# A change to a kernel

A Trainium2 kernel in raw Bass. Each change is traced through the code before it is run; then its result is given, and at the end why.

## The inputs

From the reference program:

~~~python
D_MODEL = 1024
BATCH = 1
SEQ = 1024
DEPTH = 1
DEC_BATCH = 8
DEC_SEQ = 8
PAST_LEN = 4096
PAGE_SIZE = 128
GLA_HEADS = 4
GLA_DV = D_MODEL // (2 * GLA_HEADS)
GLA_DK = GLA_DV // 2
GLA_GATE_RANK = 16
GLA_GATE_NORMALIZER = 16.0
GLA_CHUNK = 64
DIFF_HEADS = 4
DIFF_DV = D_MODEL // (2 * DIFF_HEADS)
DIFF_DH = DIFF_DV // 2
ROPE_THETA = 10000.0
Q_BLOCK = 128
_FF_RAW = -(-8 * D_MODEL // 3)
D_FF = -(-_FF_RAW // 256) * 256
PLE_DIM = 256
EPS = 1e-6
GLA_WIDTH = GLA_HEADS * GLA_DV
DIFF_WIDTH = DIFF_HEADS * DIFF_DV
MIX_WIDTH = GLA_WIDTH + DIFF_WIDTH
IN_SIZES = (GLA_HEADS * GLA_DK, GLA_HEADS * GLA_DK, GLA_WIDTH, GLA_WIDTH, GLA_GATE_RANK,
            DIFF_HEADS * 2 * DIFF_DH, DIFF_HEADS * 2 * DIFF_DH, DIFF_WIDTH)
IN_WIDTH = sum(IN_SIZES)
kernel_name = 'hybrid_gla_diffattn_step'
F32 = jnp.float32
_drawn_inputs = setup_inputs
def setup_inputs(seed: int = 0) -> dict:
    key = jax.random.key(seed)
    ks = iter(jax.random.split(key, 40))
    n_pages = PAST_LEN // PAGE_SIZE
    n_pool = (DEC_BATCH * n_pages * 5) // 4
    def nrm(shape, scale):
        return jax.random.normal(next(ks), shape, F32) * scale
    def gain(shape):
        return 1.0 + 0.05 * jax.random.normal(next(ks), shape, F32)
    perm = jax.random.permutation(next(ks), n_pool)
    page_table = perm[:DEC_BATCH * n_pages].reshape(DEC_BATCH, n_pages).astype(jnp.int32)
    return {
        'x_prompt': nrm((BATCH, SEQ, D_MODEL), 1.0),
        'x_sample': nrm((DEC_BATCH, DEC_SEQ, D_MODEL), 1.0),
        'p_prompt': nrm((DEPTH, BATCH, SEQ, PLE_DIM), 1.0),
        'p_sample': nrm((DEPTH, DEC_BATCH, DEC_SEQ, PLE_DIM), 1.0),
        'cache_k': nrm((DEPTH, n_pool, PAGE_SIZE, DIFF_HEADS, 2, DIFF_DH), 1.0),
        'cache_v': nrm((DEPTH, n_pool, PAGE_SIZE, DIFF_HEADS, DIFF_DV), 1.0),
        'state_gla': nrm((DEPTH, DEC_BATCH, GLA_HEADS, GLA_DK, GLA_DV), 1.0),
        'page_table': page_table,
        'attn_norm_g': gain((DEPTH, D_MODEL)),
        'w_in': nrm((DEPTH, D_MODEL, IN_WIDTH), D_MODEL ** -0.5),
        'w_gk2': nrm((DEPTH, GLA_GATE_RANK, GLA_HEADS * GLA_DK), GLA_GATE_RANK ** -0.5),
        'b_gk': nrm((DEPTH, GLA_HEADS * GLA_DK), 0.1),
        'q_norm_g': gain((DEPTH, DIFF_DH)),
        'k_norm_g': gain((DEPTH, DIFF_DH)),
        'lam_params': nrm((DEPTH, 4, DIFF_DH), 0.1),
        'gla_norm_g': gain((DEPTH, GLA_DV)),
        'diff_norm_g': gain((DEPTH, DIFF_DV)),
        'w_out': nrm((DEPTH, MIX_WIDTH, D_MODEL), MIX_WIDTH ** -0.5),
        'ffn_norm_g': gain((DEPTH, D_MODEL)),
        'w_ffn_gate': nrm((DEPTH, D_MODEL, D_FF), D_MODEL ** -0.5),
        'w_ffn_up': nrm((DEPTH, D_MODEL, D_FF), D_MODEL ** -0.5),
        'w_ffn_down': nrm((DEPTH, D_FF, D_MODEL), D_FF ** -0.5),
        'ple_norm_g': gain((DEPTH, D_MODEL)),
        'w_ple_gate': nrm((DEPTH, D_MODEL, D_MODEL), D_MODEL ** -0.5),
        'w_ple_proj': nrm((DEPTH, PLE_DIM, D_MODEL), PLE_DIM ** -0.5),
    }
def setup_inputs(seed=0):
    import zlib
    import numpy as np
    out = dict(_drawn_inputs(seed))
    spreads = {}
    factors = {'gla_norm_g': 3.152, 'ple_norm_g': 24.559, 'q_norm_g': 3.163, 'diff_norm_g': 3.203}
    for name, (base, spread) in spreads.items():
        noise = np.random.default_rng([zlib.crc32(name.encode()), seed]).standard_normal(out[name].shape)
        drawn = base * np.exp(spread * noise) if base else spread * noise
        out[name] = __import__('jax').numpy.asarray(drawn.astype(out[name].dtype))
    for name, factor in factors.items():
        out[name] = (out[name] * factor).astype(out[name].dtype)
    return out
~~~

## The kernel

This version passes the check below. Parts that the changes do not touch are left out, as marked.

~~~python
import math
from contextlib import ExitStack
import numpy as np
import concourse.bass as bass
from concourse import mybir
F32 = mybir.dt.float32
F32R = mybir.dt.float32r
I32 = mybir.dt.int32
ALU = mybir.AluOpType
ACT = mybir.ActivationFunctionType
AX = mybir.AxisListType
P = 128
D = 1024
NP = 1024
DB, DS = 8, 8
NS = DB * DS
# ... lines 17 to 26 left out
POOL = DB * NPG * 5 // 4
EPS = 1e-6
CHUNKS = [(0, 512), (512, 512), (NP, NS)]
TT = NP // P + 1
# ... lines 31 to 37 left out
for _name, _n in (("ident", P), ("tri", P), ("neg", 3 * P), ("pair", P), ("ones", P), ("past", 120), ("seq", NS),
                  ("row_seq", DB), ("merge", 32), ("sub0", 1), ("sub1", 1)):
# ... lines 40 to 481 left out
def gla_memory(m):
# ... lines 483 to 498 left out
    m.qblk, o = m.at("gla_qblk", o, [P, H, DB, NS])
# ... lines 500 to 504 left out
    m.s0, o = m.at("gla_s0", o, [P, 2, DB, DV])
    m.dec, o = m.at("gla_dec", o, [P, 2, 16])
    m.blk, o = m.at("gla_blk", o, [P, DB, NS])
    m.vblk, o = m.at("gla_vblk", o, [NS, 2, DB, DV])
# ... lines 509 to 514 left out
def gla(nc, io, m, ps, scr, sems):
# ... lines 516 to 537 left out
    with nc.Block() as block:
# ... lines 539 to 567 left out
        def _(gp):
# ... lines 569 to 575 left out
            for b in range(DB):
# ... lines 577 to 599 left out
        def _(act):
# ... lines 601 to 620 left out
            for pr in range(2):
# ... lines 622 to 625 left out
                act.activation(m.dec[:, pr, 8:8 + DB], m.b[:, pr, NP + DS - 1:NP + NS:DS], ACT.Exp
# ... lines 627 to 664 left out
        def _(pe):
# ... lines 666 to 732 left out
            for h in range(H):
                out = o_bank(0)[0:NS, h * DV:h * DV + DV]
                pe.matmul(out, m.atms[:, h, :], m.gvs[:, h * DV:h * DV + DV], start=True, stop=False)
                for b in range(DB):
                    ins = pe.matmul(out, m.qblk[:, h, b, :], m.s0[:, h // 2, b, :], start=False, stop=b == DB - 1)
# ... lines 738 to 758 left out
        def _(dve):
# ... lines 760 to 771 left out
            for pr in range(2):
# ... lines 773 to 786 left out
                dve.tensor_tensor(m.dq[:, pr, NP:NP + NS].rearrange("p (c n) -> p c n", n=DS), v,
                                  v[:, :, DS // 2 - 1:DS // 2].broadcast_to([P, DB, DS]), ALU.subtract
# ... lines 789 to 827 left out
            for pr in range(2):
                v = m.b[:, pr, NP:NP + NS].rearrange("p (c n) -> p c n", n=DS)
                dve.tensor_tensor(m.t2[:, pr, 0:NS].rearrange("p (c n) -> p c n", n=DS),
                                  v[:, :, DS - 1:DS].broadcast_to([P, DB, DS]), v, ALU.subtract
# ... lines 832 to 847 left out
            dve.wait_ge(s["blk_set"], 1 + DB)
            for h in range(H):
                r = slice(DK * (h % 2), DK * (h % 2) + DK)
                pr = h // 2
                dve.tensor_tensor(m.qblk[r, h], m.blk[r], m.t1[r, pr:pr + 1, 2 * NS:3 * NS].broadcast_to([DK, DB, NS]),
# ... lines 853 to 858 left out
                                  ).then_inc(s["s_masked"], 1)
            dve.wait_ge(s["v_loaded"], 32)
            def spread_v(h):
                dve.tensor_tensor(m.vblk[:, h % 2], m.gvs[:, h * DV:h * DV + DV].unsqueeze(1).broadcast_to([NS, DB, DV]),
                                  const(m, "row_seq")[0:NS].unsqueeze(2).broadcast_to([NS, DB, DV]), ALU.mult
                                  ).then_inc(s["s_vblk"], 1)
            spread_v(0)
            spread_v(1)
            dve.wait_ge(s["og_psq"], 1)
            dve.tensor_reduce(m.og_ss[:, 0:TT - 1, :].rearrange("p j h -> p (j h)"),
                              squares(0).rearrange("p (g v) -> p g v", v=DV), AX.X, ALU.add).then_inc(s["og_ss"], 1)
            dve.wait_ge(s["s_o"], 1)
            for pr in range(2):
                dve.tensor_tensor(m.s0[:, pr], m.s0[:, pr],
                                  m.dec[:, pr, 8:8 + DB].unsqueeze(2).broadcast_to([P, DB, DV]), ALU.mult
                                  ).then_inc(s["s_scaled"], 1)
            dve.wait_ge(s["s_scaled"], 2)
            for h in range(H):
                r = slice(DK * (h % 2), DK * (h % 2) + DK)
                pr = h // 2
                dve.wait_ge(s["s_state"], h + 1)
                dve.tensor_tensor(m.s0[r, pr], m.s0[r, pr],
                                  dense[1][r, 0:2, :].rearrange("p a (b v) -> p (a b) v", v=DV), ALU.add
                                  ).then_inc(s["s_added"], 1)
                if h + 2 < H:
                    spread_v(h + 2)
            dve.wait_ge(s["s_ocopied"], 1)
            last = m.og[0:NS, TT - 1, :]
            dve.tensor_tensor(squares(1), last, last, ALU.mult).then_inc(s["og_sq"], 1)
            dve.wait_ge(s["og_sq"], 1)
            dve.tensor_reduce(m.og_ss[0:NS, TT - 1, :], squares(1).rearrange("p (g v) -> p g v", v=DV), AX.X, ALU.add
                              ).then_inc(s["og_ss"], 1)
            dve.wait_ge(s["og_rstd"], 2)
            v = last.rearrange("p (h v) -> p h v", v=DV)
            dve.tensor_tensor(v, v, m.og_ss[0:NS, TT - 1, :].unsqueeze(2).broadcast_to([NS, H, DV]), ALU.mult
                              ).then_inc(s["og_normed"], 1)
            dve.wait_ge(s["gate_done"], 1)
            for j in range(TT):
                w = tokens_of(j)
                dve.wait_ge(s["o_turned"], j + 1)
                v = m.g[:, gate_of:gate_of + H, j * P:j * P + w]
                dve.tensor_tensor(v, v, misc[j % 2].rearrange("p (h t) -> p h t", t=P)[:, :, 0:w], ALU.mult
                                  ).then_inc(s["o_gated"], 1)
def attention_memory(m):
    o = O_RAW
    m.ap, o = m.at("att_p", o, [P, 2, 2, NP])
    m.wt, o = m.at("att_wt", o, [P, NP])
    ak1, o = m.at("att_k1", o, [P, 2, NP // 2])
    m.pts, o = m.at("dec_pt", o, [P, 2, 4, P])
    m.pg, o = m.at("dec_p", o, [P, 2, 4 * PAGE])
    assert o == O_RB, o
    m.av, o = m.at("att_v", o, [P, TT - 1, H * DV])
    m.vs, o = m.at("dec_new_v", o, [P, H * DV])
    ak0, o = m.at("att_k0", o, [P, 2, NP // 2])
    m.aq, o = m.at("att_q", o, [P, QR, 2, P])
    m.ak = (ak0, ak1)
    m.kr, o = m.at("dec_k", o, [P, KR, 4, H * P])
    m.vr, o = m.at("dec_v", o, [P, VR, 4, H * P])
    m.kts, o = m.at("dec_new_k", o, [P, H, NS])
    m.qs, o = m.at("dec_q", o, [P, H, NS])
    m.ptn, o = m.at("dec_ptn", o, [P, P])
    m.sc, o = m.at("att_small", o, [P, 80])
    m.osc, o = m.at("dec_osc", o, [P, DV])
    m.lamp, o = m.at("lam_prod", o, [P, 2, DK])
    assert o <= O_U + 4 * TB, o
    o = O_U + 8 * TB + 32
    m.ss, o = m.at("dec_s", o, [P, PAST + NS])
    m.kt, o = m.at("dec_kt", o, [P, 2, H, 4 * PAGE])
    m.os, o = m.at("dec_os", o, [32, DB, DV])
    m.lam, o = m.at("lam", o, [P, 4, DK])
    o = O_U + KT * TB + 32 + 38400
    m.a_o, o = m.at("att_o", o, [P, TT, H * DV])
    m.mg = m.small[:, 64:64 + KT]
    m.a_ss, o = m.at("att_o_ss", o, [P, TT, H])
    m.qb, o = m.at("dec_qb", o, [P, 2, H, 32])
    m.pn, o = m.at("dec_pn", o, [P, P])
    m.junk, o = m.at("att_o_sq", o, [P, DV])
    m.table, o = m.at("page_ids", o, [1, DB * NPG], I32)
    assert o <= END, o
KR, VR, QR, PRE = 4, 4, 4, 3
# ... lines 939 to 944 stand in the diff
HALVES = 2 * NU + 3
def blocks_of(n):
    return UNITS[n][1] + 1
def pieces_of(n):
    return 1 if blocks_of(n) <= 4 else 2
def pieces_before(n):
    return sum(pieces_of(k) for k in range(n))
class Ring:
    SLOTS = 3
    def __init__(self):
        self.index, self.emptied, self.owners = {}, {}, []
        count = {"act": 0, "dve": 0}
        def use(key, owner):
            self.index[key] = len(self.owners)
            count[owner] += 1
            self.emptied[key] = count[owner]
            self.owners.append((owner, count[owner]))
        for t in range(STEPS):
            if t < NKV:
                for h in range(H):
                    use(("keys", t, h), "act" if h < 3 else "dve")
            b, last = divmod(t - LAG - NG, NG)
            if last == 0 and 0 <= b < DB:
                use(("merge", b), "act")
            v = t - LAG
            if 0 <= v < NKV:
# ... lines 971 to 977 stand in the diff
        return self.index[key] % self.SLOTS
    def filled(self, key):
        return self.index[key] + 1
    def before(self, key):
        r = self.index[key] - self.SLOTS
        return self.owners[r] if r >= 0 else None
def load_pages(eng, m, cache, ring, slot, sem, n):
    for p in range(4):
        page = eng.value_load(m.table[0:1, 4 * n + p:4 * n + p + 1], min_val=0, max_val=POOL - 1)
        eng.dma_start(ring[:, slot, p:p + 1, :], cache[bass.ds(page, 1)].rearrange("o t f -> t o f")).then_inc(sem, 16)
def load_keys(eng, m, scr, h, part, sem):
    c, r = divmod(part, 2)
    eng.dma_start(m.ak[h % 2][DK * r:DK * r + DK, c, :], scr["kT"][h, r, DK * c:DK * c + DK, :]).then_inc(sem, 16)
def load_queries(eng, m, scr, n, sem):
    h, i = UNITS[n]
    for r in range(2):
        eng.dma_start(m.aq[DK * r:DK * r + DK, n % QR], scr["qT"][h, i]).then_inc(sem, 16)
def attention(nc, io, m, ps, scr, sems):
    names = ("lam_in lam_step scored mask_done max_done neg_max exp_done rcp_done w_done turned wt_copied o_done o_copied "
             "ln_done rstd_done normed")
    s = {n: sems("p3_" + n) for n in names.split()}
    names = ("new_in new_v_in zero_done qb_ready ring_filled ring_act ring_dve s_full s_taken mx negm exp_done "
             "expn_done pv_done final scale_set")
    d = {n: sems("p4_" + n) for n in names.split()}
    k_in = [sems(f"p3_k_in{h}") for h in range(H)]
    q_in = [sems(f"p3_q_in{r}") for r in range(QR)]
    k_page_in = [sems(f"p4_k_in{r}") for r in range(KR)]
    v_page_in = [sems(f"p4_v_in{r}") for r in range(VR)]
    w_out_in = [sems(f"p5_w_in{u}") for u in range(2)]
    os_stored = sems("p4_os_stored")
    w_out_scaled, gain_set = sems("p5_w_scaled"), sems("p5_gain_set")
    ident = const(m, "ident")
    ring = Ring()
    bank = lambda n: ps["all"][:, n, :]
    ring_bank = lambda key: bank(2 + ring.slot(key))
    W_BANK, S_BANK, O_BANK = bank(5), bank(6), bank(7)
    score_banks = ps["all"][:, 0:2, :]
    SC = DK ** -0.5
    mx_p, neg_p, sums, rcp = (m.sc[:, 4 * k:4 * k + 4].rearrange("p (u c) -> p u c", u=2) for k in range(4))
    neg_lam = m.sc[:, 20:21]
    mx, esum, ssum, cs, negm = (m.sc[:, 24:33], m.sc[:, 34:52].rearrange("p (u g) -> p u g", u=2), m.sc[:, 52:54],
                                m.sc[:, 54:56], m.sc[:, 56:58])
    def shown(i):
        return i // 2 + 1
    def score_view(i):
        return score_banks[:, :, 0:shown(i) * P]
    def diagonal(i):
        a = (shown(i) - 1) * P
        return score_banks[:, :, a:a + P]
    def mask(i):
        a, _ = CONST_COLS["neg"]
        a += P if i % 2 == 0 else 0
        return m.consts[:, a:a + 2 * P].rearrange("p (b n) -> p b n", b=2)
    with nc.Block() as block:
        @block.sync
        def _(sp):
            sp.dma_start(m.qs[:, :, :], scr["qS"].rearrange("h p t -> p h t")).then_inc(d["new_in"], 16)
            sp.dma_start(m.kts[:, :, :], scr["kS"].rearrange("h p t -> p h t")).then_inc(d["new_in"], 16)
            sp.dma_start(m.lam[:, :, :], io["lam_params"].broadcast_to([P, 4, DK])).then_inc(s["lam_in"], 16)
            for n in range(PRE, KR):
                load_pages(sp, m, io["cache_k"], m.kr, n, k_page_in[n], n)
            sp.dma_start(m.vs[0:NS, :], io["new_v_sample"]).then_inc(d["new_v_in"], 16)
            first_of = {1: KR, 2: KR + 17, 3: KR + 33}
            for n in range(KR, NKV):
                sp.wait_ge(d["ring_filled"], ring.filled(("keys", n - KR, H - 1)))
                load_pages(sp, m, io["cache_k"], m.kr, n % KR, k_page_in[n % KR], n)
                for h, first in first_of.items():
                    if first <= n < first + 4:
                        if h >= 2 and n == first:
                            sp.wait_ge(s["scored"], 2 * 8 * (h - 1))
                        load_keys(sp, m, scr, h, n - first, k_in[h])
                unit = n // 2 + 1
                if n % 2 == 0 and QR <= unit < NU:
                    sp.wait_ge(s["scored"], 2 * (unit - QR) + 2)
                    load_queries(sp, m, scr, unit, q_in[unit % QR])
            sp.wait_ge(s["o_done"], NU)
            for u in range(2):
                sp.dma_start(m.raw[:, u], io["w_out"].rearrange("o (k p) n -> p (o k) n", p=P)[:, :, u * P:u * P + P]
                             ).then_inc(w_out_in[u], 16)
            sp.wait_ge(d["ring_act"], ring.emptied["merge", DB - 1])
# ... lines 1058 to 1074 left out
        def _(act):
# ... lines 1076 to 1078 left out
            def prompt_exps(k):
                if not 0 <= k < 2 * NU:
                    return
                n, c = divmod(k, 2)
# ... lines 1083 to 1107 left out
            def exps(v):
                b, g = divmod(v, NG)
# ... lines 1110 to 1118 left out
                if g == 0:
                    if b:
                        act.wait_ge(d["ring_filled"], ring.filled(("new_p", b - 1)))
                    act.activation(m.pn[:, 0:NS], m.ss[:, PAST:PAST + NS], ACT.Exp, scale=SC,
                                   bias=negm[:, b % 2:b % 2 + 1], accum_out=esum[:, b % 2, NG:NG + 1]
# ... lines 1124 to 1127 left out
            for t in range(STEPS):
                v = t - LAG
                n, c = divmod(t, 2)
                first_group = 0 <= v < NKV and v % NG == 0
# ... lines 1132 to 1147 left out
                if t >= LAG + NG and (t - LAG - NG) % NG == 0:
                    copy_os((t - LAG - NG) // NG)
# ... lines 1150 to 1157 left out
        def _(pe):
            def prompt_scores(k):
                if k >= 2 * NU:
                    return
                n, c = divmod(k, 2)
                (h, i), u = UNITS[n], UNITS[n][0] % 2
                if n % 8 == 0 and c == 0 and h:
                    pe.wait_ge(k_in[h], 64)
                if c == 0 and n >= QR:
                    pe.wait_ge(q_in[n % QR], 32 * (n // QR))
                if k:
                    pe.wait_ge(s["exp_done"], k)
                for r in range(2):
                    rows = slice(DK * r, DK * r + DK)
                    ins = pe.matmul(score_banks[:, r, 0:shown(i) * P], m.aq[rows, n % QR, c, :],
                                    m.ak[u][rows, c, 0:shown(i) * P], start=True, stop=True)
                ins.then_inc(s["scored"], 1)
# ... lines 1175 to 1200 left out
                key = ("keys", t, h)
                emptied(key)
                for p in range(4):
                    ins = pe.transpose(ring_bank(key)[:, p * P:p * P + P], m.kr[:, t % KR, p, h * P:h * P + P], ident)
                ins.then_inc(d["ring_filled"], 1)
            def score(k):
                b, g = divmod(k, NG)
                pe.wait_ge(d["ring_act"], ring.emptied["keys", k, 2])
                pe.wait_ge(d["ring_dve"], ring.emptied["keys", k, 3])
                if g == 0:
                    pe.wait_ge(d["qb_ready"], 2 * b + 2)
                if k:
                    pe.wait_ge(d["s_taken"], k)
                for h in range(H):
                    ins = pe.matmul(S_BANK[32 * h:32 * h + 32, :], m.qb[:, b % 2, h, :], m.kt[:, k % 2, h, :],
                                    start=True, stop=True, tile_position=(0, 32 * h))
                ins.then_inc(d["s_full"], 1)
            def score_new(b):
                if b == 0:
                    pe.wait_ge(d["new_in"], 32)
                key = ("new_s", b)
                emptied(key)
                for h in range(H):
                    ins = pe.matmul(ring_bank(key)[32 * h:32 * h + 32, 0:NS], m.qb[:, b % 2, h, :], m.kts[:, h, :],
                                    start=True, stop=True, tile_position=(0, 32 * h))
                ins.then_inc(d["ring_filled"], 1)
            def turn_new_p(b):
                pe.wait_ge(d["expn_done"], b + 1)
                emptied(("new_p", b))
                pe.transpose(ring_bank(("new_p", b))[:, 0:P], m.pn[:, :], ident).then_inc(d["ring_filled"], 1)
            def turn_p(v):
                pe.wait_ge(d["exp_done"], v + 1)
                emptied(("p", v))
                for p in range(4):
                    ins = pe.transpose(ring_bank(("p", v))[:, p * P:p * P + P], m.pg[:, v % 2, p * P:p * P + P], ident)
                ins.then_inc(d["ring_filled"], 1)
            def values(v):
                b, g = divmod(v, NG)
                if g == 0:
                    pe.wait_ge(d["ring_dve"], ring.emptied["new_p", b])
                    if b == 0:
                        pe.wait_ge(d["new_v_in"], 16)
                    else:
                        pe.wait_ge(d["final"], 4 * b)
                    for h in range(H):
                        pe.matmul(O_BANK[32 * h:32 * h + 32, 0:DV], m.ptn[:, 32 * h:32 * h + 32],
                                  m.vs[:, h * DV:h * DV + DV], start=True, stop=False, tile_position=(0, 32 * h),
                                  skip_group_check=True)
                pe.wait_ge(d["ring_dve"], ring.emptied["p", v])
                pe.wait_ge(v_page_in[v % VR], 64 * (v // VR + 1))
                for p in range(4):
                    for h in range(H):
                        ins = pe.matmul(O_BANK[32 * h:32 * h + 32, 0:DV], m.pts[:, v % 2, p, 32 * h:32 * h + 32],
                                        m.vr[:, v % VR, p, h * P:h * P + P], start=False, stop=g == NG - 1 and p == 3,
                                        tile_position=(0, 32 * h), skip_group_check=True)
                ins.then_inc(d["pv_done"], 1)
            def merge(b):
                pe.wait_ge(d["final"], 4 * b + 4)
                emptied(("merge", b))
                pe.matmul(ring_bank(("merge", b))[0:32, 0:DV], const(m, "merge"), m.osc[:, :], start=True, stop=True
                          ).then_inc(d["ring_filled"], 1)
            pe.wait_ge(d["zero_done"], 4)
            for t in range(STEPS):
                v = t - LAG
                n, c = divmod(t, 2)
                if t < NKV:
                    turn_keys(t, 0)
                    turn_keys(t, 1)
                if c == 0 and 0 <= n - 2 < NU:
                    prompt_out(n - 2)
                if c == 1 and 0 <= n - 1 < NU:
                    prompt_turn(n - 1, 0)
                if t < NKV:
                    turn_keys(t, 2)
                    turn_keys(t, 3)
                if t >= LAG + NG and (t - LAG - NG) % NG == 0:
                    merge((t - LAG - NG) // NG)
                if 0 <= v < NKV:
                    if v % NG == 0:
                        turn_new_p(v // NG)
# ... lines 1281 to 1291 stand in the diff
        def _(dve):
            dve.tensor_copy(m.mg[:, 0:4], gain(m, "mix")[:, 0:4]).then_inc(gain_set, 1)
            dve.tensor_scalar(m.mg[:, 4:8], gain(m, "mix")[:, 4:8], 1.0 - LAM_INIT, None, ALU.mult
                              ).then_inc(gain_set, 1)
            dve.memset(m.qb[:], 0.0).then_inc(d["zero_done"], 1)
            dve.memset(m.pn[:, NS:P], 0.0).then_inc(d["zero_done"], 1)
            dve.memset(m.vs[NS:P, :], 0.0).then_inc(d["zero_done"], 1)
            dve.memset(m.sc[:, 58:60], 0.0).then_inc(d["zero_done"], 1)
            dve.wait_ge(s["lam_in"], 16)
            dve.tensor_tensor(m.lamp[:, :, :], m.lam[:, 0:4:2, :], m.lam[:, 1:4:2, :], ALU.mult
                              ).then_inc(s["lam_step"], 1)
            dve.wait_ge(s["lam_step"], 1)
            dve.tensor_reduce(m.sc[:, 16:18], m.lamp[:, :, :], AX.X, ALU.add).then_inc(s["lam_step"], 1)
            dve.wait_ge(s["lam_step"], 3)
            dve.scalar_tensor_tensor(neg_lam, m.sc[:, 19:20], -LAM_INIT, m.sc[:, 18:19], ALU.add, ALU.subtract
                                     ).then_inc(s["lam_step"], 1)
            dve.wait_ge(s["lam_step"], 4)
            dve.scalar_tensor_tensor(cs[:, 0:1], const(m, "sub1"), neg_lam, const(m, "sub0"), ALU.mult, ALU.add
                                     ).then_inc(d["scale_set"], 1)
            def prompt_maxima(k):
                if k >= 2 * NU:
                    return
                n, c = divmod(k, 2)
                i, u = UNITS[n][1], n % 2
                dve.wait_ge(s["scored"], k + 1)
                dve.tensor_tensor(diagonal(i), diagonal(i), mask(i), ALU.add).then_inc(s["mask_done"], 1)
                dve.wait_ge(s["mask_done"], k + 1)
                dve.tensor_reduce(mx_p[:, u, c:c + 1], score_view(i), AX.XY, ALU.max).then_inc(s["max_done"], 1)
                dve.wait_ge(s["max_done"], k + 1)
                dve.tensor_scalar(neg_p[:, u, c:c + 1], mx_p[:, u, c:c + 1], -SC, None, ALU.mult).then_inc(s["neg_max"], 1)
            def prompt_combine(n):
                i, u = UNITS[n][1], n % 2
                w = (i + 1) * P
                dve.wait_ge(s["exp_done"], 2 * n + 2)
                if n >= 2:
                    dve.wait_ge(s["o_copied"], n - 1)
                dve.reciprocal(rcp[:, u, :], sums[:, u, :]).then_inc(s["rcp_done"], 1)
                dve.wait_ge(s["rcp_done"], 2 * n + 1)
                dve.scalar_tensor_tensor(rcp[:, u, 1:2], rcp[:, u, 1:2], neg_lam, sums[:, u, 0:1], ALU.mult, ALU.mult
                                         ).then_inc(s["rcp_done"], 1)
                dve.wait_ge(s["rcp_done"], 2 * n + 2)
                dve.scalar_tensor_tensor(m.ap[:, u, 0, 0:w], m.ap[:, u, 1, 0:w], rcp[:, u, 1:2], m.ap[:, u, 0, 0:w],
                                         ALU.mult, ALU.add).then_inc(s["w_done"], 1)
            def norm_prompt(h):
                dve.wait_ge(s["rstd_done"], 1)
                v = m.a_o[:, 0:TT - 1, h * DV:h * DV + DV]
                dve.tensor_tensor(v, v, m.a_ss[:, 0:TT - 1, h:h + 1].broadcast_to([P, TT - 1, DV]), ALU.mult
                                  ).then_inc(s["normed"], 1)
            def queries(b):
                if b >= 2:
                    dve.wait_ge(d["ring_filled"], ring.filled(("new_s", b - 2)))
                for c in range(2):
                    r = slice(DK * c, DK * c + DK)
                    dve.tensor_copy(m.qb[r, b % 2, :, DS * c:DS * c + DS], m.qs[r, :, b * DS:b * DS + DS]
                                    ).then_inc(d["qb_ready"], 1)
            def take_keys(t, h):
                dve.wait_ge(d["ring_filled"], ring.filled(("keys", t, h)))
                if t >= 2:
                    dve.wait_ge(d["s_full"], t - 1)
                dve.tensor_copy(m.kt[:, t % 2, h, :], ring_bank(("keys", t, h))).then_inc(d["ring_dve"], 1)
# ... lines 1352 to 1358 stand in the diff
                    dve.wait_ge(d["exp_done"], k - NG + 1)
                dve.tensor_copy(m.ss[:, 512 * g:512 * g + 512], S_BANK).then_inc(d["s_taken"], 1)
            def take_new(b):
                key = ("new_s", b)
                dve.wait_ge(d["ring_filled"], ring.filled(key))
                dst = m.ss[:, PAST:PAST + NS]
                if b:
                    dve.wait_ge(d["expn_done"], b)
                a = CONST_COLS["past"][0] + 56 - b * DS
# ... lines 1368 to 1376 stand in the diff
                if b:
                    dve.wait_ge(d["pv_done"], NG * (b - 1) + 1)
                dve.tensor_copy(m.ptn[:, :], ring_bank(("new_p", b))[:, 0:P]).then_inc(d["ring_dve"], 1)
            def take_p(v):
                dve.wait_ge(d["ring_filled"], ring.filled(("p", v)))
                if v >= 2:
                    dve.wait_ge(d["pv_done"], v - 1)
                dve.tensor_copy(m.pts[:, v % 2].rearrange("p a b -> p (a b)"), ring_bank(("p", v))).then_inc(d["ring_dve"], 1)
            def final_scale(b):
                dve.wait_ge(d["exp_done"], NG * b + NG)
                dve.wait_ge(d["expn_done"], b + 1)
                dve.tensor_reduce(ssum[:, 0:1], esum[:, b % 2, :], AX.X, ALU.add).then_inc(d["final"], 1)
                dve.wait_ge(d["final"], b * 4 + 1)
                dve.reciprocal(ssum[:, 0:1], ssum[:, 0:1]).then_inc(d["final"], 1)
                dve.wait_ge(d["final"], b * 4 + 2)
                dve.tensor_tensor(cs[:, 1:2], ssum[:, 0:1], cs[:, 0:1], ALU.mult).then_inc(d["final"], 1)
            def finalize(b):
                dve.wait_ge(d["final"], b * 4 + 3)
                dve.wait_ge(d["pv_done"], NG * b + NG)
                if b:
                    dve.wait_ge(d["ring_filled"], ring.filled(("merge", b - 1)))
                dve.tensor_scalar(m.osc[:, :], O_BANK[:, 0:DV], cs[:, 1:2], None, ALU.mult).then_inc(d["final"], 1)
            dve.wait_ge(d["zero_done"], 4)
            dve.wait_ge(d["scale_set"], 1)
            dve.wait_ge(d["new_in"], 32)
            queries(0)
            for t in range(STEPS):
                v = t - LAG
                n, c = divmod(t, 2)
                if t >= LAG + NG and (t - LAG - NG) % NG == 0:
                    finalize((t - LAG - NG) // NG)
# ... lines 1408 to 1416 stand in the diff
                    if v % NG == 0:
                        take_new_p(v // NG)
                    take_p(v)
                if c == 0 and 0 <= n - 1 < NU:
                    prompt_combine(n - 1)
                prompt_maxima(t)
                if t % NG == 4 and t // NG + 1 < DB:
                    queries(t // NG + 1)
                if t >= LAG + NG - 1 and (t - LAG - NG + 1) % NG == 0:
                    final_scale((t - LAG - NG + 1) // NG)
                if HALVES < t <= HALVES + H:
                    norm_prompt(t - HALVES - 1)
def dense_memory(m):
    m.h, o = m.at("h", O_U, [P, KT, T])
    second = O_U + KT * TB + 32
    m.xr, o = m.at("x_again", second, [P, TT, D])
    assert o <= second + 38400, o
    m.osqs, _ = m.at("sample_o_sq", O_U, [P, H * DV])
    m.hhi, o = m.at("h_hi", second, [P, KT, T], F32R)
    m.hlo, _ = m.at("h_lo", O_XL, [P, KT, T], F32R)
    m.tg, o = m.at("t_gate", o, [P, 2, T])
    m.tu, o = m.at("t_up", o, [P, 2, T])
    assert o <= END, o
    both, o = m.at("rstd_and_sum", O_RB, [P, 2, T])
    m.rb, m.acc = both[:, 0], both[:, 1]
    assert o <= O_XH, o
    m.zhi, o = m.at("hidden_hi", O_XH, [P, 2, 2, T], F32R)
    m.zlo, o = m.at("hidden_lo", o, [P, 2, 2, T], F32R)
    assert o <= O_XL, o
    m.phi, o = m.at("p_hi", O_XH, [P, 2, T], F32R)
    m.plo, o = m.at("p_lo", o, [P, 2, T], F32R)
    m.pwhi, o = m.at("w_proj_hi", o, [P, 2, KT, P], F32R)
    m.pwlo, o = m.at("w_proj_lo", o, [P, 2, KT, P], F32R)
    assert o <= O_XL, o
    o = second + KT * TB + 32
    three, o = m.at("ple_gate_and_y", o, [P, 3, T])
    m.gt, m.gp = three[:, 0], three[:, 1:3]
    m.p_in, _ = m.at("p_in", o, [P, TT, PLE])
    m.ys, o = m.at("y_stage", o, [P, 2, TT, P])
    assert o <= END, o
def h_hi(act, m, s, n):
    if n >= 2:
        act.wait_ge(s["h_sum"], n - 1)
    act.activation(m.tg[:, n % 2], m.h[:, n], ACT.Square).then_inc(s["h_sq"], 1)
    act.activation(m.hhi[:, n], m.h[:, n], ACT.Copy).then_inc(s["h_hi"], 1)
def h_sum(eng, m, s, n):
    eng.wait_ge(s["h_sq"], n + 1)
    if n == 0:
        eng.tensor_copy(m.acc, m.tg[:, 0]).then_inc(s["h_sum"], 1)
    else:
        eng.wait_ge(s["h_sum"], n)
        eng.tensor_tensor(m.acc, m.acc, m.tg[:, n % 2], ALU.add).then_inc(s["h_sum"], 1)
def h_lo(dve, m, s, n):
    dve.tensor_tensor(m.hlo[:, n], m.h[:, n], f32(m.hhi[:, n]), ALU.subtract).then_inc(s["h_lo"], 1)
def rstd_pe(pe, m, ps, s):
    for q in range(3):
        if q == 2:
            pe.wait_ge(s["rb_ln"], 1)
        pe.matmul(ps["misc"][q % 2][:, 0:SPAN], const(m, "ones"), m.acc[:, q * SPAN:q * SPAN + SPAN],
                  start=True, stop=True).then_inc(s["ss_full"], 1)
def rstd_act(act, m, ps, s):
    for q in range(3):
        act.wait_ge(s["ss_full"], q + 1)
        act.activation(m.rb[:, q * SPAN:q * SPAN + SPAN], ps["misc"][q % 2][:, 0:SPAN], ACT.Ln, scale=1.0 / D,
                       bias=m.eps[:, :]).then_inc(s["rb_ln"], 1)
    act.wait_ge(s["rb_ln"], 3)
    act.activation(m.rb, m.rb, ACT.Exp, scale=-0.5).then_inc(s["rb_done"], 1)
def mixer(nc, io, m, ps, scr, sems):
    names = ("w_scaled w_hi w_lo product_done evacuated g_hi g_lo o_sq o_ss o_ln o_rstd o_normed o_turned o_hi "
             "o_lo pad_set x_turned h_hi h_sq h_sum")
    s = {n: sems("p5_" + n) for n in names.split()}
    w_in = [sems(f"p5_w_in{u}") for u in range(2)]
    x_in = [sems(f"p5_x_in{g}") for g in range(3)]
    x_taken = [sems(f"p5_x_taken{u}") for u in range(2)]
    ffn_w_in = [sems(f"p6_w_in{u}") for u in range(2)]
    ffn_w_scaled = sems("p6_w_scaled")
    os_stored, os_in = sems("p4_os_stored"), sems("p5_os_in")
    dense, misc = ps["dense"], ps["misc"]
    ident = const(m, "ident")
    w_dram = io["w_out"].rearrange("o (k p) n -> p (o k) n", p=P)
    groups = [(0, 4), (4, 8), (8, 9)]
    x_steps = [(k, g) for k in range(KT) for g in range(3)]
    last = m.a_o[0:NS, TT - 1, :]
    last_ss = m.a_ss[0:NS, TT - 1, :]
    with nc.Block() as block:
        @block.sync
        def _(sp):
            sp.wait_ge(os_stored, 16 * H)
            sp.dma_start(last, scr["os"]).then_inc(os_in, 16)
# ... lines 1506 to 1620 left out
        def _(dve):
# ... lines 1622 to 1639 left out
            dve.tensor_tensor(m.osqs[0:NS, :], last, last, ALU.mult).then_inc(s["o_sq"], 1)
            dve.wait_ge(s["o_sq"], 1)
            dve.tensor_reduce(last_ss, m.osqs[0:NS, :].rearrange("p (h v) -> p h v", v=DV), AX.X, ALU.add
# ... lines 1643 to 1646 left out
            v = last.rearrange("p (h v) -> p h v", v=DV)
# ... lines 1648 to 2083 left out
def make_tables():
# ... lines 2085 to 2100 left out
    put("row_seq", (s[:, None] // DS == np.arange(DB)[None, :]).astype(np.float32))
# ... lines 2102 to 2106 left out
    pos = np.concatenate([np.arange(NP), PAST + np.tile(np.arange(DS), DB), np.zeros(T - NP - NS)]).astype(np.float32)
# ... lines 2108 to 2134 left out
_OUTS = [("y_prompt", (1, NP, D), (1, NP, D)), ("y_sample", (DB, DS, D), (DB, DS, D)),
         ("new_k_prompt", (NP, H * P), (1, 1, NP, H, 2, DK)), ("new_v_prompt", (NP, H * DV), (1, 1, NP, H, DV)),
         ("new_gla_prompt", (H, DK, DV), (1, 1, H, DK, DV)),
         ("new_k_sample", (NS, H * P), (1, DB, DS, H, 2, DK)), ("new_v_sample", (NS, H * DV), (1, DB, DS, H, DV)),
         ("new_gla_sample", (DB, H, DK, DV), (1, DB, H, DK, DV))]
# ... lines 2140 to 2153 left out
    host.update(cache_k=a["cache_k"].reshape(POOL, PAGE, H * P), cache_v=a["cache_v"].reshape(POOL, PAGE, H * DV),
                gains=gains, consts=consts, cos=cos, sin=sin)
# ... lines 2156 to 2165 left out
~~~

## The check

Each version is built for the chip and then run in the instruction-level simulator with its race detector on. The run must end, and the outputs must be finite and agree with the reference within bounds. A version can fail by a data race, a semaphore race, a deadlock, NaN or inf, wrong values, a read of memory that it has not written, or a refusal by the build. The simulator fills memory that was never written with NaN and refuses most reads of bytes that still belong to an earlier tile. The race detector takes semaphore waits and drains, with what follows from them, as order. Queue order serves between TensorE's matmuls and transposes, except in the row-tile case below; on another engine it does not order a compute instruction's write after an earlier compute instruction's read, whatever the distance. It also counts as data races, when nothing orders them, two engines on one PSUM bank and 32-partition quadrant, reads included; two matmuls from different row tiles of one tiling mode into one bank and quadrant; and two Pool instructions in which different Q7 cores both read or both write the same 16 partitions, the cores being counted from each operand's start partition. A wait on an engine's compute instruction covers its earlier compute instructions. Most reads of SBUF or PSUM bytes last written under another tensor's name are refused, padding included.

## Change 1, to the kernel above

~~~diff
--- before.py
+++ after.py
@@ -939,6 +939,7 @@
 NG = NPG // 4
 NKV = DB * NG
 LAG = NG + 1
+NEW_AT = NG - 2
 STEPS = NKV + LAG + 1
 UNITS = [(h, i) for h in range(H) for i in (0, 7, 1, 6, 2, 5, 3, 4)]
 NU = len(UNITS)
@@ -971,7 +972,7 @@
                 if v % NG == 0:
                     use(("new_p", v // NG), "dve")
                 use(("p", v), "dve")
-            b, last = divmod(t - NG, NG)
+            b, last = divmod(t - NEW_AT, NG)
             if last == 0 and 0 <= b < DB:
                 use(("new_s", b), "dve")
     def slot(self, key):
@@ -1281,11 +1282,11 @@
                     turn_p(v)
                 if c == 1 and 0 <= n - 1 < NU and pieces_of(n - 1) == 2:
                     prompt_turn(n - 1, 1)
-                prompt_scores(t)
                 if 1 <= t <= NKV:
                     score(t - 1)
-                if t and t % NG == 0 and t // NG <= DB:
-                    score_new(t // NG - 1)
+                prompt_scores(t)
+                if t % NG == NEW_AT and t // NG < DB:
+                    score_new(t // NG)
                 if 0 <= v < NKV:
                     values(v)
         @block.vector
@@ -1352,7 +1353,9 @@
             def max_scores(k):
                 b, g = divmod(k, NG)
                 dve.wait_ge(d["s_full"], k + 1)
-                dve.tensor_reduce(mx[:, g:g + 1], S_BANK, AX.X, ALU.max)
+                ins = dve.tensor_reduce(mx[:, g:g + 1], S_BANK, AX.X, ALU.max)
+                if g == NG - 1:
+                    ins.then_inc(d["mx"], 1)
             def copy_scores(k):
                 b, g = divmod(k, NG)
                 if b:
@@ -1368,9 +1371,10 @@
                 dve.tensor_tensor(dst, ring_bank(key)[:, 0:NS], m.consts[:, a:a + NS], ALU.add).then_inc(d["ring_dve"], 1)
                 dve.wait_ge(d["ring_dve"], ring.emptied[key])
                 dve.tensor_reduce(mx[:, NG:NG + 1], dst, AX.X, ALU.max).then_inc(d["mx"], 1)
-                dve.wait_ge(d["mx"], b * 2 + 1)
+            def batch_max(b):
+                dve.wait_ge(d["mx"], b * 3 + 2)
                 dve.tensor_reduce(ssum[:, 1:2], mx, AX.X, ALU.max).then_inc(d["mx"], 1)
-                dve.wait_ge(d["mx"], b * 2 + 2)
+                dve.wait_ge(d["mx"], b * 3 + 3)
                 dve.tensor_scalar(negm[:, b % 2:b % 2 + 1], ssum[:, 1:2], -SC, None, ALU.mult).then_inc(d["negm"], 1)
             def take_new_p(b):
                 dve.wait_ge(d["ring_filled"], ring.filled(("new_p", b)))
@@ -1408,9 +1412,11 @@
                 if 0 <= t - 2 < NKV:
                     max_scores(t - 2)
                 if 0 < t - 1 <= NKV and (t - 1) % NG == 0:
-                    take_new((t - 1) // NG - 1)
+                    batch_max((t - 1) // NG - 1)
                 if 0 <= t - 2 < NKV:
                     copy_scores(t - 2)
+                if (t - 1) % NG == NEW_AT and (t - 1) // NG < DB:
+                    take_new((t - 1) // NG)
                 if t < NKV:
                     take_keys(t, 3)
                 if 0 <= v < NKV:
~~~

### Trace

1. The hunks in order.
 - Hunk 1 adds `NEW_AT = NG - 2`. With 32 pages per sequence NG=8, so NKV=64, LAG=9, NEW_AT=6, STEPS=74.
 - Hunk 2 moves the `("new_s", b)` entry of `Ring` from step 8b+8 to step 8b+6 (ring banks 2 to 4, `ring_filled`, `ring_dve`).
 - Hunk 3, TensorE: `score(t - 1)` (bank 6) now precedes `prompt_scores(t)` (banks 0 and 1); `score_new` moves to `t % NG == NEW_AT`.
 - Hunk 4: `max_scores` increments `mx` when g is 7.
 - Hunk 5: `take_new` is split; `batch_max` waits for `b * 3 + 2` and `b * 3 + 3`. It touches `mx`, `ssum`, `negm`.
 - Hunk 6, VectorE: `batch_max` takes the old place of `take_new`; `take_new` runs after `copy_scores` when `(t - 1) % NG == NEW_AT`.

2. Do `Ring` and TensorE order fills alike? `divmod(t - NEW_AT, NG)` has remainder 0 with 0 <= b < 8 at t = 6, 14, ..., 62. TensorE tests `t % NG == NEW_AT and t // NG < DB`: the same steps, b = 0..7. At t=70 both exclude it (b=8). At t=14 the model has keys 0..3, p(5), new_s(1). TensorE does `turn_keys` 0..3, `turn_p`, then `score_new(1)`. The moved `prompt_scores` fills no ring bank. `filled` therefore agrees, for sync's waits as well.

3. Does VectorE empty in that order? `emptied` for new_s(b) follows p of step 8b+6 and precedes keys 3 of step 8b+7. On VectorE `take_p` ends the ring work of step 8b+6. Step 8b+7 meets the condition ((t-1)%8 is 6), so `take_new(b)` runs, then `take_keys(t, 3)`. By hand for b=0: keys 3 of steps 0..6 give `ring_dve` 1 to 7, new_s(0) gives 8, keys(7,3) gives 9. For b=7, `take_new(7)` is at t=63. At t=0, (t-1)%8 is 7; at t=71, t-1=70 gives 8, excluded. The inner wait on `ring.emptied[key]` is met by the add just before it.

4. Ring reuse as a source of deadlock. For b=0, new_s(0) waits for the third entry back: at t=6 no p exists (v=-3), so that is keys(6,1), a ScalarE copy. For b>=1, v=8b-3 is valid and it is keys(t,2). Later, keys(8b+7, 2) waits for new_s(b). `take_new(b)` is preceded on VectorE at step 8b+7 by `max_scores(8b+5)`, which needs `score(8b+5)` from TensorE step 8b+6, already issued ahead of `score_new`. It is also preceded by `copy_scores(8b+5)`, waiting for `exp_done` of 8b-2, thus `exps(8b-3)`. That belongs to ScalarE step 8b+6 under the lag `v = t - LAG`. For b=0 the wait is absent. None of these needs TensorE's later fills of step 8b+7, so the visible cycle does not close. ScalarE's exact inner order is left out.

5. Could `score(t - 1)` before `prompt_scores(t)` block? `score(k)` needs keys k emptied, `s_taken` of k, and qb. `s_taken` reaches t-1 from `copy_scores(t - 2)` in VectorE step t. This stands before `prompt_maxima(t)`, the reader of `scored` t+1. `copy_scores(t-2)` needs `exps(t-10)` from ScalarE step t-1. `prompt_combine` at even t needs both exponentials of unit n-1, whose scores were issued by step t-1. `score` thus depends on no result of `prompt_scores(t)`. Bank 6 and banks 0 and 1 are distinct, and the increment order within `scored` and within `s_full` is unchanged.

6. Is `qb` ready for the earlier `score_new`? `score_new` has no `qb_ready` wait. `score(8b)` at TensorE step 8b+1 waits for `2 * b + 2`, before step 8b+6. For b=0, it runs at step 1. `new_in` is waited for by `score_new(0)` itself. `kts` is DMA-written under its own name.

7. Does the `queries` guard still protect the last reader? `queries(b)` overwrites half b%2 after waiting for new_s(b-2). That is no longer the last reader: with b=2, new_s(0) is step 6, while `score(6)` and `score(7)` read the half at steps 7 and 8. This looks like a lost write-after-read order. However `queries(2)` sits at VectorE step 12, after `max_scores(10)`, which waits for `s_full` 11. That increment follows scores 6 and 7 on TensorE; the Trainium skill's TensorE page says matmuls start and complete in program order. In general `s_full` has reached 8(b-1)+3, above the needed 8(b-1). The suspicion closes.

8. The `mx` count. Batch 0: `take_new(0)` at t=7 gives 1; `max_scores(7)` at t=9 gives 2; `batch_max(0)` waits for 2 and its reduction gives 3, then waits for 3. Batch 3: 10 at t=31, 11 at t=33, wait for 11, then 12. Batch 7: 22 at t=63, 23 at t=65, then 24. All increments are VectorE's own, in queue order, so no other increment can satisfy a wait early. The wait for 3b+2 sits on `max_scores(8b+7)` and covers the earlier `max_scores` and the write of column 8, so all nine columns are visible. The first read at t=9 finds columns 0..7 written by steps 2..9 and column 8 at step 7.

9. Small buffers reused. `max_scores(8b+8)` overwrites column 0 at step 8b+10, after `batch_max(b)` waited for 3b+3 on its own read. `take_new(b+1)` overwrites column 8 later still. `ssum[:, 1:2]` is rewritten in `batch_max(b+1)` after a wait whose increment comes behind the `negm` instruction of batch b, so its read is covered. `ssum[:, 0:1]` is another column. `negm` half b%2 was read by ScalarE for batch b-2; `copy_scores(8b+6)` has waited for `exp_done` 8b-1, well beyond that batch.

10. The new-score tail `m.ss[:, PAST:PAST + NS]`. `take_new(b)` writes it at step 8b+7, after `expn_done` of b, meaning the exponential of batch b-1, which belongs to ScalarE step 8b+1. Thus the two-step-earlier write does not destroy unread data. The earlier VectorE reduction over the same bytes is covered by `batch_max(b-1)`'s wait. ScalarE reads the tail for batch b at step 8b+9; the wait before that read is left out, but `negm` b+1 is incremented after `take_new(b)` and follows it through the `mx` waits.

11. PSUM. `max_scores` and `copy_scores` read bank 6. The next `score` waits for `s_taken`, whose increment on the copy covers the earlier maximum, the `g == 7` one included. `batch_max` touches only SBUF between them. The new_s bank is refilled by TensorE only after `emptied`. The add in `take_new` has one PSUM input and one SBUF input, as before, and fp32 output.

12. Timing of the batch end: `turn_new_p(b)` at TensorE step 8b+9 waits for the `expn_done` that needs `negm` b+1 from VectorE step 8b+9. There, `finalize(b-1)` needs values up to 8b-1 (TensorE step 8b+8), and `batch_max(b)` needs `score(8b+7)` (step 8b+8). `copy_scores(8b+7)` comes after `batch_max` and waits for `exps(8b-1)`, of ScalarE step 8b+8. No wait reaches forward.

13. Weighing. Ring model, fills and empties agree; the `mx` arithmetic agrees for first, middle and last batch; values are the same maxima over the same nine columns. The riskiest new access is the overwrite of `qb` once `score_new` has ceased to be its last reader, closed by `dve.wait_ge(d["s_full"], k + 1)` in `max_scores`. The remaining doubt is ScalarE's omitted order, which the diff leaves alone. The forecast is a pass.

Verdict before the run: it passes the check (chance of passing: 93 in 100).

### Result

The version passed the check. It also gave the right result on a Trainium2 chip.

## Why change 1 passed

A near version failed with a data race:

~~~text
RaceCondition: Single-core race (core 0)
READ(att_small_109) without proper synchronization with prior op WRITE(att_small_109) which is DVE instruction #402, but this READ is only synchronized with DVE instructions through #400.
Prior Instruction I-16498 : DVE TensorReduce wait:S[p4_s_full]>=8 out=[dt.float32@att_small_109_set+31:[[80, 128], [1, 1]]] in=[dt.float32@psum_set+3072:[[4096, 128], [1, 512]]] op=AluOpType.max axis=AxisListType.X 
Current Instruction I-16500 : DVE TensorReduce wait:S[p4_mx]>=1 out=[dt.float32@att_small_109_set+53:[[80, 128], [1, 1]]] in=[dt.float32@att_small_109_set+24:[[80, 128], [1, 9]]] op=AluOpType.max axis=AxisListType.X  update:S[p4_mx]++1
~~~

From that version to this one:

~~~diff
--- before.py
+++ after.py
@@ -1354,5 +1354,7 @@
                 b, g = divmod(k, NG)
                 dve.wait_ge(d["s_full"], k + 1)
-                dve.tensor_reduce(mx[:, g:g + 1], S_BANK, AX.X, ALU.max)
+                ins = dve.tensor_reduce(mx[:, g:g + 1], S_BANK, AX.X, ALU.max)
+                if g == NG - 1:
+                    ins.then_inc(d["mx"], 1)
             def copy_scores(k):
                 b, g = divmod(k, NG)
@@ -1371,7 +1373,7 @@
                 dve.tensor_reduce(mx[:, NG:NG + 1], dst, AX.X, ALU.max).then_inc(d["mx"], 1)
             def batch_max(b):
-                dve.wait_ge(d["mx"], b * 2 + 1)
+                dve.wait_ge(d["mx"], b * 3 + 2)
                 dve.tensor_reduce(ssum[:, 1:2], mx, AX.X, ALU.max).then_inc(d["mx"], 1)
-                dve.wait_ge(d["mx"], b * 2 + 2)
+                dve.wait_ge(d["mx"], b * 3 + 3)
                 dve.tensor_scalar(negm[:, b % 2:b % 2 + 1], ssum[:, 1:2], -SC, None, ALU.mult).then_inc(d["negm"], 1)
             def take_new_p(b):
~~~

`batch_max` reads all nine columns of `mx`. Before the change, the awaited reduction in `take_new` came after `max_scores(8b+7)`. A wait on an engine's compute instruction covers its earlier compute instructions, by the check's stated rule, so that one wait covered column 7 too. The change moves `take_new(0)` to step 7, while `max_scores(7)` runs at step 9, directly before `batch_max(0)`.

The near version kept `b * 2 + 1` and left `max_scores` without an increment, so its wait was met by the step 7 reduction. The message shows this: the writer waits for `p4_s_full` >= 8 and writes offset 31, which is 24 + 7, column 7 of `mx`. The reader waits for `p4_mx` >= 1, reads nine elements from 24 and writes 53, `ssum[:, 1:2]`. The writer is DVE #402, and the reader is ordered only through #400.

Here `ins.then_inc(d["mx"], 1)` for `g == NG - 1` and the wait for `b * 3 + 2` place the order on the writer of column 7, the column written last. The counts are 1, 2, 3 for batch 0 and 22, 23, 24 for batch 7. That queue order does not make a VectorE read after write safe is also stated by the Trainium skill's VectorE page, measured on trn2. The version passed the check and, separately, gave the right result on a chip. The near version on a chip is not run.

The trace in hindsight. The forecast was right. Step 8 decided it: it counted 1, 2, 3 for batch 0 and put the wait for 3b+2 on `max_scores(8b+7)`, which is the very order the near version lacked. Step 13 named the `qb` overwrite as the riskiest access instead; step 7's closure holds (`s_full` 11 at VectorE step 12, 8 needed), but the near run shows the `mx` wait as the fragile place. Steps 4, 5, 9, 10 and 12 used ScalarE's order or waits, whose lines are partly left out; the pass settles for the simulator that no deadlock or race arises there.

To carry over. When a VectorE producer is moved ahead of another producer of the same small buffer, check that the consumer's wait covers the last producer now issued (by an increment on it or on a later VectorE compute instruction), unless a drain orders them, and recount that semaphore for the first, a middle and the last batch.
